# A change to a kernel

A Trainium2 kernel in Tile. Each change is traced through the code before it is run; then its result is given, and at the end why.

## The inputs

From the reference program:

~~~python
D_MODEL = 1024
BATCH = 1
SEQ = 2048
DEPTH = 1
CONV_WIDTH = 256
CONV_GROUPS = 4
DW_CONV_LEN = 31
GDN_HEADS = 4
GDN_HEAD_DIM = 64
GDN_WIDTH = GDN_HEADS * GDN_HEAD_DIM
GDN_SHORT_CONV = 4
GDN_CHUNK = 64
DIFF_HEADS = 4
DIFF_QK_DIM = 64
DIFF_V_DIM = 2 * DIFF_QK_DIM
DIFF_WIDTH = DIFF_HEADS * DIFF_V_DIM
MIX_WIDTH = CONV_WIDTH + GDN_WIDTH + DIFF_WIDTH
ATTN_BLOCK = 128
D_FF = -(-(8 * D_MODEL) // (3 * 256)) * 256
RMS_EPS = 1e-6
LN_EPS = 1e-5
IN_CONV = 2 * CONV_WIDTH
IN_GDN_QKV = 3 * GDN_WIDTH
IN_GDN_Z = GDN_WIDTH
IN_GDN_AB = 2 * GDN_HEADS
IN_DIFF_QK = DIFF_HEADS * 2 * DIFF_QK_DIM
IN_DIFF_V = DIFF_WIDTH
SPLIT_1 = IN_CONV
SPLIT_2 = SPLIT_1 + IN_GDN_QKV
SPLIT_3 = SPLIT_2 + IN_GDN_Z
SPLIT_4 = SPLIT_3 + IN_GDN_AB
SPLIT_5 = SPLIT_4 + IN_DIFF_QK
SPLIT_6 = SPLIT_5 + IN_DIFF_QK
IN_WIDTH = SPLIT_6 + IN_DIFF_V
kernel_name = 'hymba_style_conv_gdn_diffattn_block'
_first_inputs = setup_inputs
_narrow_inputs = setup_inputs
~~~

## The kernel

This version passes the check below. Parts that the changes do not touch are left out, as marked.

~~~python
from contextlib import ExitStack
import numpy as np
import concourse.bass as bass
import concourse.tile as tile
from concourse import mybir
from concourse.masks import make_identity
from concourse._compat import with_exitstack
F32 = mybir.dt.float32
F32R = mybir.dt.float32r
AF = mybir.ActivationFunctionType
ALU = mybir.AluOpType
AX = mybir.AxisListType
PSUM = bass.MemoryType.PSUM
DRAM = bass.MemoryType.DRAM
P = 128
S = 2048
D = 1024
KD = D // P
U = 512
NU = S // U
TU = U // P
IN_W = 3080
H = 4
C = 64
DFF = 2816
NF = DFF // P
WS = 1024
SLOPES = [2.0 ** (-2 * (i + 1)) for i in range(H)]
NEG = -1e30
COL_CONV = 0
COL_QKV = 512
COL_Z = 1280
COL_DQ = 1544
COL_DK = 2056
COL_DV = 2568
def bcast(ap, n):
    return ap.unsqueeze(len(ap.shape)).to_broadcast(list(ap.shape) + [n])
@with_exitstack
def body(ctx: ExitStack, tc: tile.TileContext, x, norm1_g, w_in, conv_dw_w, conv_dw_b,
         conv_ln_g, conv_ln_b, gdn_conv_w, gdn_a_log, gdn_dt_bias, gdn_norm_w, diff_lambda,
         diff_subln_w, w_out, norm2_g, w_ffn_in, w_ffn_out, final_norm_g, out, dbg=None):
    nc = tc.nc
    V, G, A, T = nc.vector, nc.gpsimd, nc.scalar, nc.tensor
    dbg = dbg or {}
    xf = x.rearrange("b s d -> (b s) d")
    of = out.rearrange("b s d -> (b s) d")
    dram = ctx.enter_context(tc.tile_pool(name="dram", bufs=1, space=DRAM))
    yT = dram.tile([D, S], F32, name="yT", tag="yT")
    qs = dram.tile([2, H, P, S], F32, name="qs", tag="qs")
    ks = dram.tile([2, H, P, S], F32, name="ks", tag="ks")
    vs = dram.tile([2, S, 512], F32, name="vs", tag="vs")
    xp = dram.tile([U, D], F32, name="xp", tag="xp")
    zd = dram.tile([S, 256], F32, name="zd", tag="zd")
    gL = [dram.tile([H, U, C], F32, name=f"gL{u}", tag=f"gL{u}") for u in range(NU)]
    gT = [dram.tile([2, 2, H, 8, 32, 32], F32, name=f"gT{u}", tag=f"gT{u}") for u in range(NU)]
    const = ctx.enter_context(tc.tile_pool(name="const", bufs=1))
    ident = const.tile([P, P], F32, name="ident", tag="ident")
    make_identity(nc, ident)
    def cst(shape, name):
        return const.tile(shape, F32, name=name, tag=name)
    nhalf = cst([P, 32], "nhalf")
    V.memset(nhalf, -0.5)
    magic = float(0x5F3759DF)
    def rsqrt_v(pool, name, x, n):
        y = pool.tile([P, n], F32, name=f"{name}y", tag=f"rsy{n}", bufs=1)
        t = pool.tile([P, n], F32, name=f"{name}t", tag=f"rst{n}", bufs=1)
        yi, ti = y.bitcast(mybir.dt.int32), t.bitcast(mybir.dt.int32)
        V.tensor_scalar(ti, x.bitcast(mybir.dt.int32), 1, None, op0=ALU.logical_shift_right)
        V.tensor_scalar(yi, ti, -1.0, magic, op0=ALU.mult, op1=ALU.add)
        for _ in range(3):
            V.scalar_tensor_tensor(t, y, -0.5, y, op0=ALU.mult, op1=ALU.mult)
            V.tensor_tensor(t, t, x, op=ALU.mult)
            V.scalar_tensor_tensor(y, t, 1.5, y, op0=ALU.add, op1=ALU.mult)
        return y
    def rsqrt(out_, in_, n):
        G.tensor_tensor(out_, in_, nhalf[:, :n], op=ALU.pow)
    wpool = ctx.enter_context(tc.tile_pool(name="wpool", bufs=1))
    wcount = [0]
    def hp(n=4000):
        return tc.high_priority(offset=n)
    split = {}
    def load_w(src, a, b, key=None):
        i = wcount[0]
        wcount[0] += 1
        n = a * b
        w = wpool.tile([P, 2, WS], F32R, name=f"wp{i}", tag="wp", bufs=3)
        if key in split:
            with hp():
                nc.sync.dma_start(w[:, :, :n].bitcast(F32), split[key])
        else:
            raw = wpool.tile([P, WS], F32, name=f"wr{i}", tag="wraw", bufs=2)
            with hp():
                nc.sync.dma_start(raw[:, :n].rearrange("p (a b) -> p a b", a=a), src)
                for q in (slice(0, n // 2), slice(n // 2, n)):
                    A.copy(w[:, 0, q], raw[:, q])
                    G.tensor_tensor(w[:, 1, q], raw[:, q], w[:, 0, q].bitcast(F32), op=ALU.subtract)
            if key is not None:
                d = split[key] = dram.tile([P, 2, n], F32, name=f"ws{i}", tag=f"ws{i}")
                nc.sync.dma_start(d, w[:, :, :n].bitcast(F32))
        return tuple(w[:, l, :n].rearrange("p (a b) -> p a b", a=a) for l in range(2))
    def w_in_pieces(c0, n):
        v = w_in[0].rearrange("(k p) c -> p k c", p=P)
        ks_ = ((0, 4), (4, 8)) if n <= 256 else ((0, 3), (3, 6), (6, 8))
        return [(a, load_w(v[:, a:b, c0:c0 + n], b - a, n, ("i", c0, a))) for a, b in ks_]
    def w_col_piece(w, c0):
        key = ("i", c0) if w is w_in else None
        return load_w(w[0].rearrange("(k p) c -> p k c", p=P)[:, :, c0:c0 + P], KD, P, key)
    def mm3(ps, lh, ll, rh, rl, start, stop):
        T.matmul(ps, lhsT=lh, rhs=rh, start=start, stop=False)
        T.matmul(ps, lhsT=lh, rhs=rl, start=False, stop=False)
        T.matmul(ps, lhsT=ll, rhs=rh, start=False, stop=stop)
    class Rot:
        def __init__(self, shape, dt, *slots):
            self.shape, self.dt, self.slots, self.i = shape, dt, list(slots), 0
        def add(self, *slots):
            self.i = len(self.slots)
            self.slots += slots
        def __call__(self, name, shape=None):
            pool, tag = self.slots[self.i % len(self.slots)]
            self.i += 1
            return pool.tile(self.shape if shape is None else shape, self.dt if shape is None else F32, name=name,
                             tag=tag, bufs=1)
    def slots(pool, tag, n):
        return [(pool, f"{tag}{i}") for i in range(n)]
    def bank(*b):
        return Rot([P, 512], F32, *b)
    class Views:
        def __init__(self, dt, *parts):
            self.dt, self.parts, self.i = dt, parts, 0
        def __call__(self, name):
            v = self.parts[self.i % len(self.parts)]
            self.i += 1
            return v if self.dt is F32 else v.bitcast(self.dt)
    gctx = ctx.enter_context(ExitStack())
    gd = gctx.enter_context(tc.tile_pool(name="gd", bufs=1, side="right"))
    ps_sc = gctx.enter_context(tc.tile_pool(name="ps_sc", bufs=1, space=PSUM, side="right"))
    ps_mm = ctx.enter_context(tc.tile_pool(name="ps_mm", bufs=1, space=PSUM))
    mmt = bank(*slots(ps_mm, "mm", 2))
    p1b = ctx.enter_context(tc.tile_pool(name="p1b", bufs=1))
    p1ctx = ExitStack()
    p1 = p1ctx.enter_context(tc.tile_pool(name="p1", bufs=1))
    p1bctx = ExitStack()
    ps_tp = p1bctx.enter_context(tc.tile_pool(name="ps_tp", bufs=2, space=PSUM))
    ps_ga = p1bctx.enter_context(tc.tile_pool(name="ps_ga", bufs=1, space=PSUM))
    ps_ca = p1bctx.enter_context(tc.tile_pool(name="ps_ca", bufs=1, space=PSUM))
    x0 = [p1b.tile([P, D], F32, name=f"x1_0_{tt}", tag=f"x1{tt}") for tt in range(2)]
    xq = gd.tile([P, 3, D], F32, name="x1_0_2", tag="qtok", bufs=2)
    x0 += [xq[:, i] for i in range(2)]
    g1b = xq[:, 2]
    g1r = p1.tile([KD, P], F32, name="g1r", tag="cc")
    with hp(20000):
        nc.sync.dma_start(x0[0], xf[0:P, :])
        nc.sync.dma_start(g1b, norm1_g.to_broadcast([P, D]))
    for tt in range(1, TU):
        with hp(20000 if tt == 1 else 3000):
            nc.sync.dma_start(x0[tt], xf[tt * P:(tt + 1) * P, :])
    nc.sync.dma_start(g1r, norm1_g.rearrange("o (k p) -> (o k) p", p=P))
    g1T = cst([P, KD], "g1T")
    stg = p1.tile([40, 256], F32, name="stg", tag="pr")
    nc.sync.dma_start(stg[0:31, 0:256], conv_dw_w[0])
# ... lines 161 to 163 left out
    stq = gd.tile([4, 768], F32, name="stq", tag="L")
# ... lines 165 to 167 left out
    nw = cst([P, 1], "nw")
    nc.sync.dma_start(nw[0:64, :], gdn_norm_w.rearrange("o e -> e o"), allow_slow_non_contiguous=True)
    nc.sync.dma_start(nw[64:128, :], gdn_norm_w.rearrange("o e -> e o"), allow_slow_non_contiguous=True)
    alog = cst([P, H], "alog")
    nc.sync.dma_start(alog, gdn_a_log.to_broadcast([P, H]))
    dtb = cst([P, H], "dtb")
    nc.sync.dma_start(dtb, gdn_dt_bias.to_broadcast([P, H]))
    nea = cst([P, H], "nea")
    A.activation(nea, alog, AF.Exp)
# ... lines 177 to 183 left out
    G.affine_select(triu, bones, pattern=[[1, P]], compare_op=ALU.is_ge, fill=0.0, base=0,
                    channel_multiplier=-1)
# ... lines 186 to 196 left out
    V.memset(Sbd, 0.0)
    X64 = cst([P, H, TU, C], "X64")
    V.memset(X64, 0.0)
    hist4 = cst([P, 6, 3], "hist4")
    V.memset(hist4, 0.0)
    hist30 = cst([P, 2, 30], "hist30")
    V.memset(hist30, 0.0)
    def tpt(name):
        return ps_tp.tile([P, 512], F32, name=name, tag="tp")
    def sct_(name):
        return ps_sc.tile([P, 512], F32, name=name, tag="sc")
    def ln1(u):
        xts = list(x0) if u == 0 else []
        for tt in range(TU if u else 0):
            xt = p1b.tile([P, D], F32, name=f"x1_{u}_{tt}", tag=f"x1{tt % 2}")
            nc.scalar.dma_start(xt, xf[u * U + tt * P:u * U + (tt + 1) * P, :])
            xts.append(xt)
        hts = [(p1, p1b)[u % 2 == 0].tile([P, 2, 4, U], F32R, name=f"ht{u}_{g}", tag=f"ht{g}") for g in range(2)]
        for tt in range(TU):
            xt = xts[tt]
            ss = p1.tile([P, 1], F32, name=f"nss{u}_{tt}", tag="nss", bufs=2)
            s2 = p1.tile([P, 2], F32, name=f"ns2{u}_{tt}", tag="ns2", bufs=2)
            for g in range(2):
                xg, sq = xt[:, g * 512:(g + 1) * 512], hts[g][:, 0, :, tt * P:(tt + 1) * P]
                if u == 0 and g == 1:
                    V.tensor_tensor_reduce(out=sq, in0=xg.rearrange("p (k t) -> p k t", k=4),
# ... lines 223 to 250 left out
    def x_tile8(ps, hts, piece):
        wh, wl = piece
        for k in range(KD):
            g, kk = k // 4, k % 4
            mm3(ps, wh[:, k, :], wl[:, k, :], hts[g][:, 0, kk, :], hts[g][:, 1, kk, :], k == 0, k == KD - 1)
    def y_tile(ps, hts, pieces, tt):
        ts_ = slice(tt * P, (tt + 1) * P)
        for k0, (wh, wl) in pieces:
            for i in range(wh.shape[1]):
                k = k0 + i
                g, kk = k // 4, k % 4
                mm3(ps, hts[g][:, 0, kk, ts_], hts[g][:, 1, kk, ts_], wh[:, i, :], wl[:, i, :], k == 0, k == KD - 1)
    def gdn_conv(u, ps, ft, qtok):
        ut = p1.tile([P, 3 + U], F32, name=f"ut{u}_{ft}", tag="ut", bufs=2)
# ... lines 265 to 268 left out
        c = p1.tile([P, U], F32, name=f"cc{u}_{ft}", tag="cc")
# ... lines 270 to 272 left out
        tp = tpt(f"gtp{u}_{ft}")
        A.activation(tp, c, AF.Tanh, scale=0.5)
        V.scalar_tensor_tensor(ut[:, 0:U], tp, 1.0, c, op0=ALU.add, op1=ALU.mult)
        for tt in range(TU):
            T.transpose(tp[:, tt * P:(tt + 1) * P], ut[:, tt * P:(tt + 1) * P], ident)
        A.copy(qtok[:, :, ft * P:(ft + 1) * P], tp.rearrange("p (t c) -> p t c", t=TU))
    def sm(u, name, n=16, bufs=1):
        return gd.tile([P, n], F32, name=f"{name}{u}", tag=name, bufs=bufs)
    def v3(t):
        return t.rearrange("p (t h) -> p t h", h=H)
    def gdn_gates(u, abt):
        aa, e, s, y, g, be = (sm(u, n) for n in ("aa", "se", "ssx", "sy", "sg", "be"))
# ... lines 285 to 287 left out
        V.tensor_tensor(ab_, ab_, aa, op=ALU.min)
# ... lines 289 to 291 left out
        V.tensor_tensor(s, s, e, op=ALU.mult)
        V.tensor_tensor(y, s, s, op=ALU.mult)
# ... lines 294 to 296 left out
        V.scalar_tensor_tensor(p, p, 1.0, s, op0=ALU.add, op1=ALU.mult)
        V.tensor_scalar_max(aa, aa, 0.0)
        V.scalar_tensor_tensor(p, p, 2.0, aa, op0=ALU.mult, op1=ALU.add)
        V.tensor_tensor(v3(g), v3(p), nea.unsqueeze(1).to_broadcast([P, TU, H]), op=ALU.mult)
        A.activation(v3(be), abt[:, :, 4:8], AF.Tanh, scale=0.5)
        V.tensor_scalar(be, be, 0.5, 0.5, op0=ALU.mult, op1=ALU.add)
# ... lines 303 to 305 left out
        tp = tpt(f"gcs{u}")
# ... lines 307 to 315 left out
        return dict(g=v3(g), be=v3(be), G=v3(Gc), E1=v3(E1), Ek=v3(Ek),
                    EGL=EGL.rearrange("p (t h c) -> p t h c", h=H, c=2))
    def gdn_decays(u, sc):
        L = sc["L"] = gd.tile([P, H, TU, C], F32, name=f"L{u}", tag="L")
        QKT = sc["QKT"] = gd.tile([P, H, TU, C], F32, name=f"Q{u}", tag="QKT", bufs=2)
        def m4(m):
            return m.unsqueeze(1).unsqueeze(1).to_broadcast([P, 2, H, C])
        for t0 in range(0, TU, 2):
            t2 = slice(t0, t0 + 2)
            tg = gd.tile([P, 2, H, C], F32, name=f"tg{u}_{t0}", tag="dd")
            V.tensor_tensor(tg, m4(mT), bcast(sc["g"][:, t2, :], C), op=ALU.mult)
            gr = ps_ga.tile([P, 512], F32, name=f"gr{u}_{t0}", tag="ga")
            T.matmul(gr, lhsT=bones, rhs=tg.rearrange("p t h c -> p (t h c)"), start=True, stop=True)
            bm = gd.tile([P, 2, H, C], F32, name=f"bm{u}_{t0}", tag="tg")
            G.tensor_tensor(bm, m4(mN), bcast(sc["be"][:, t2, :], C), op=ALU.mult)
            Lt, Qt = (d_[:, :, t2, :].rearrange("p h t c -> p t h c") for d_ in (L, QKT))
            V.tensor_tensor(Qt, gr.rearrange("p (t h c) -> p t h c", t=2, h=H), bcast(sc["G"][:, t2, :], C),
                            op=ALU.subtract)
# ... lines 334 to 339 left out
    def gdn_scales(u, qtok, sc):
        ss = gd.tile([P, TU, 8], F32, name=f"gss{u}", tag="gss")
        for tt in range(TU):
# ... lines 343 to 355 left out
        V.tensor_tensor(c2[:, :, 4:8], sc["be"], sc["E1"], op=ALU.mult)
        V.tensor_tensor(c2[:, :, 4:8], c2[:, :, 4:8], rk, op=ALU.mult)
        V.tensor_tensor(c3[:, :, 0:4], sc["Ek"], rk, op=ALU.mult)
        V.tensor_scalar_mul(c3[:, :, 4:8], sc["be"], -0.5)
        sc.update(c1=c1, c2=c2, c3=c3)
    def gdn_unit(u, qtok, sc):
        L, QKT = sc["L"], sc["QKT"]
        def qkh(tt):
            return qtok[:, tt, 0:512].rearrange("p (h d) -> p h d", d=C)
        for tt in range(TU):
            pr = p1.tile([P, 8, C], F32, name=f"pr{u}_{tt}", tag="pr")
            V.tensor_tensor(pr, qkh(tt), bcast(sc["c1"][:, tt, :], C), op=ALU.mult)
            kq1 = p1.tile([P, 2, 2, P], F32, name=f"kq1_{u}_{tt}", tag="kq1")
# ... lines 369 to 374 left out
            for hp in range(2):
                kk = ps_ga.tile([P, 512], F32, name=f"kk{u}_{tt}_{hp}", tag="ga")
# ... lines 377 to 386 left out
        Lg = gd.tile([64, 32, 32], F32, name=f"Lg{u}", tag="Lg")
        Tt = gd.tile([64, 32, 32], F32, name=f"Tt{u}", tag="Tt")
# ... lines 389 to 393 left out
        for j in range(31):
            n = 31 - j
            tm = gd.tile([64, 256], F32, name=f"tm{u}_{j}", tag="tg")
# ... lines 397 to 403 left out
        T1 = gd.tile([P, H, TU, 32], F32, name=f"T1_{u}", tag="Lg")
# ... lines 405 to 419 left out
        ys = gd.tile([P, TU * H, 32], F32, name=f"ys{u}", tag="dd")
        for r0 in (0, 64):
            A.copy(ys[r0:r0 + 32], yp[r0:r0 + 32, :].rearrange("p (h x) -> p h x", x=32))
        wp = sct_(f"wp{u}")
# ... lines 424 to 431 left out
        def scan_in(tt):
            pg_ = gd.tile([P, 8, C], F32, name=f"prg{u}_{tt}", tag="prg")
            V.tensor_tensor(pg_, qkh(tt), bcast(sc["c2"][:, tt, :], C), op=ALU.mult)
            kdv = gd.tile([P, 8, C], F32, name=f"kd{u}_{tt}", tag="kd", bufs=2)
            G.tensor_tensor(kdv, qtok[:, tt, 256:768].rearrange("p (h d) -> p h d", d=C),
                            bcast(sc["c3"][:, tt, :], C), op=ALU.mult)
            WQ = gd.tile([P, 2, 256], F32, name=f"kq2_{u}_{tt}", tag="kq2", bufs=2)
            zr = gd.tile([P, 256], F32, name=f"zr{u}_{tt}", tag="zr", bufs=2)
            nc.scalar.dma_start(zr, zd[u * U + tt * P:u * U + (tt + 1) * P, :])
            return pg_, kdv, WQ, zr
        def scan_tr(tt, ch, pg_, WQ, ps):
            cs = slice(ch * C, ch * C + C)
            for h in range(H):
                T.matmul(ps[h % 2 * C:h % 2 * C + C, 256 + h // 2 * C:256 + h // 2 * C + C], lhsT=pg_[cs, 4 + h, :],
                         rhs=X64[cs, h, tt, :], start=True, stop=True, skip_group_check=True)
            T.transpose(ps[:, 384:512], pg_[:, 2 * ch:2 * ch + 2, :].rearrange("p h d -> p (h d)"), ident)
            A.copy(WQ[:, ch, :], ps[:, 256:512])
# ... lines 449 to 451 left out
        for tt in range(TU):
            _, kdv, WQ, zr = nin
            op = ps_sc.tile([P, 512], F32, name=f"op{u}_{tt}", tag="o")
            for ch in range(2):
# ... lines 456 to 467 left out
                vn = gd.tile([P, 256], F32, name=f"vn{u}_{tt}_{ch}", tag="vn")
# ... lines 469 to 484 left out
            os_ = gd.tile([P, H, C], F32, name=f"os{u}_{tt}", tag="os")
# ... lines 486 to 488 left out
            so = gd.tile([P, H], F32, name=f"so{u}_{tt}", tag="so")
# ... lines 490 to 494 left out
            tp = ps_sc.tile([P, 512], F32, name=f"ot{u}_{tt}", tag="o")
# ... lines 496 to 498 left out
            yg = gd.tile([P, 2, P], F32, name=f"yg{u}_{tt}", tag="yg", bufs=2)
# ... lines 500 to 502 left out
    def conv_taps(u, hc):
        acc2 = gd.tile([P, 2, U], F32, name=f"ca{u}", tag="ca")
        for ct in range(2):
            acc = ps_ca.tile([P, U], F32, name=f"cp{u}_{ct}", tag="cp")
            for j in range(31):
                w, hj = cwT[:, ct, j:j + 1], hc[:, ct, j:j + U]
                if j == 0:
                    V.tensor_scalar(acc, hj, w, cwT[:, ct, 31:32], op0=ALU.mult, op1=ALU.add)
                else:
                    V.scalar_tensor_tensor(acc2[:, ct, :] if j == 30 else acc, hj, w, acc, op0=ALU.mult, op1=ALU.add)
        return acc2
    def conv_ln(u, acc2):
        def pst(name):
            return (tpt if u < NU - 1 else mmt)(name)
        for tt in range(TU):
# ... lines 518 to 521 left out
            st = gd.tile([P, 6], F32, name=f"cst{u}_{tt}", tag="cst", bufs=2)
            V.bn_stats(st, tp[:, 0:256])
            mv = gd.tile([P, 2], F32, name=f"cmv{u}_{tt}", tag="cmv", bufs=2)
            V.bn_aggr(mv, st)
            rs_ = gd.tile([P, 1], F32, name=f"crs{u}_{tt}", tag="crs", bufs=2)
            V.tensor_scalar_add(rs_, mv[:, 1:2], 1e-5)
            rsqrt(rs_, rs_, 1)
            xn = gd.tile([P, 256], F32, name=f"cxn{u}_{tt}", tag="cxn", bufs=2)
# ... lines 530 to 535 left out
        for ct in range(2):
            yl = acc2[:, ct, :]
            ty = gd.tile([P, U], F32, name=f"cy{u}_{ct}", tag="cm", bufs=CMB)
# ... lines 539 to 541 left out
    CMB = 1
    HT = {0: ln1(0)}
    tp = tpt("tpg")
# ... lines 545 to 547 left out
        tp = tpt(f"tpc{ct}")
        T.transpose(tp[:, 0:34], stg[0:34, ct * P:(ct + 1) * P], ident[0:34, 0:34])
        V.tensor_copy(cwT[:, ct, :], tp[:, 0:34])
    tp = tpt("tpq")
    for ft in range(6):
# ... lines 553 to 556 left out
    QT, SC = {}, {}
    DP = 500
    PB = (1, 5)
    GP = 500
    CP = 1000
    SP = 6000
    def gdn_in(u):
        hts = HT[u]
        pc = w_in_pieces(COL_Z, 264)
        abt = gd.tile([P, TU, 8], F32, name=f"abt{u}", tag="abt")
        for tt in range(TU):
            ps = mmt(f"mz{u}_{tt}")
            y_tile(ps[:, 0:264], hts, pc, tt)
            zs = gd.tile([P, 256], F32, name=f"zs{u}_{tt}", tag="zs", bufs=2)
# ... lines 571 to 579 left out
        qtok = QT[u] = gd.tile([P, TU, 768], F32, name=f"qtok{u}", tag="qtok", bufs=2)
        for ft in range(6):
# ... lines 582 to 588 left out
    def conv_in(u):
        hts = HT[u]
        hc = gd.tile([P, 2, 30 + U], F32, name=f"hc{u}", tag="hc")
# ... lines 592 to 604 left out
    def attn_qk(u):
        hts, tok = HT[u], slice(u * U, (u + 1) * U)
        for (col, dst, scl) in ((COL_DQ, qs, 0.125), (COL_DK, ks, 1.0)):
            for h in range(H):
# ... lines 609 to 611 left out
                qh = p1.tile([P, U], F32R, name=f"qh{u}_{col}_{h}", tag="qe", bufs=QEB)
                ql = p1.tile([P, U], F32R, name=f"ql{u}_{col}_{h}", tag="qe", bufs=QEB)
# ... lines 614 to 622 left out
    def attn_v(u):
        hts = HT[u]
        for gi_ in range(2):
            pc = w_in_pieces(COL_DV + 256 * gi_, 256)
            for t2 in range(0, TU, 2):
# ... lines 628 to 630 left out
                qe = [p1.tile([P, 2, 256], F32R, name=f"ve{u}_{gi_}_{t2}_{l}", tag="qe", bufs=QEB) for l in range(2)]
# ... lines 632 to 639 left out
    QEB = 2
# ... lines 641 to 645 left out
    lv = gd.tile([P, 4, C], F32, name="lv", tag="os")
    nc.sync.dma_start(lv.rearrange("p a b -> p (a b)"),
                      diff_lambda.rearrange("o a b -> o (a b)").to_broadcast([P, 4 * C]))
    lp = gd.tile([P, 2, C], F32, name="lp", tag="vn")
    V.tensor_tensor(lp, lv[:, 0::2, :], lv[:, 1::2, :], op=ALU.mult)
    le = cst([P, 2], "le")
    V.tensor_reduce(le, lp, axis=AX.X, op=ALU.add)
# ... lines 653 to 655 left out
    def dists(n):
        t = AT["dm"](f"dm{n}")
        G.iota(t, pattern=[[1, n]], base=-(n - P), channel_multiplier=-1, allow_small_or_imprecise_dtypes=True)
        G.affine_select(t, t, pattern=[[-1, n]], compare_op=ALU.is_ge, fill=NEG, base=n - P, channel_multiplier=1)
        return t
    def attn_scores(h, i, c, qq, kt_, ls, sps):
        W = (i + 1) * P
# ... lines 663 to 698 left out
    def attn_pair(h, j, qq, kt_, vt):
        ptile = []
        ls = AT["ls"](f"ls{h}_{j}")
        for b_, i in enumerate((2 * j, 2 * j + 1)):
            W = (i + 1) * P
# ... lines 704 to 755 left out
        on = AT["on"](f"on{h}_{j}")
# ... lines 757 to 760 left out
        G.tensor_tensor(so, so, l2, op=ALU.add)
# ... lines 762 to 764 left out
        t2 = tot(f"t2{h}_{j}")
# ... lines 766 to 787 left out
    def load_q(h, j):
        qq = []
        for c in range(2):
            q = AT["qq"](f"qq{h}_{j}_{c}")
            for r in range(2):
                nc.sync.dma_start(q[r * C:r * C + C].bitcast(F32),
                                  qs[:, h, c * C:c * C + C, j * 256:(j + 1) * 256].rearrange("l p t -> p l t"))
            qq.append(q)
        return qq
    def attn_unit(u):
        for h in range(H):
            kts, vts = load_kv(h, u)
            for j in (2 * u, 2 * u + 1):
                f = yield from attn_pair(h, j, load_q(h, j), kts, vts)
                yield from attn_finish(*f)
    def run(gen):
        while True:
            try:
                next(gen)
            except StopIteration as e:
                return e.value
    def f3(t):
        return t.rearrange("p (l t) -> p l t", l=2)
    def f4(t):
        return t.rearrange("p (l t c) -> p l t c", l=2, t=4)
    def cut(t, n, m):
        return [t[:, i * n:(i + 1) * n] for i in range(m)]
    def small(take):
        return {n: take(w, m) for n, w, m in (("ls", 4, 4), ("mx", 6, 6), ("rl", 1, 4), ("aso", 2, 2), ("al2", 2, 2))}
    AT = {}
    HALF = U
    CV = {}
    for step in ("I0 C0 G0 V0 N1 K0 L0 I1 G1 N2 C1 L1 K1 V1 I2 G2 C2 N3 K2 I3 G3 L2 C3 V2 A0 K3 V3 L3").split():
# ... lines 821 to 825 left out
        elif what == "G":
            with hp(GP):
                gdn_unit(u, QT[u], SC[u])
        elif what == "K":
# ... lines 830 to 836 left out
        else:
            p1bctx.close()
            ps0 = ctx.enter_context(tc.tile_pool(name="ps0", bufs=1, space=PSUM, reuse_waits="tile"))
            b0 = slots(ps0, "b0", 4)
            sct, ptt, tot, pot = (bank(b) for b in b0)
            E0, W0 = (p1b.tile([P, 4096], F32, name=f"arena{g}", tag=f"ht{g}") for g in range(2))
            X0, X1 = (p1b.tile([P, D], F32, name=f"arenx{g}", tag=f"x1{g}") for g in range(2))
            Ep, Wp = cut(E0, 1024, 4), cut(W0, 1024, 4)
            Eq = [e[:, 512:1024] for e in Ep]
            AT.update(e0=Views(F32, *(e[:, 0:512] for e in Ep)), dm=Views(F32, Eq[0]), ob=Views(F32, *cut(Eq[1], 256, 2)),
                      e1=Views(F32, *Eq[2:4]), on=Views(F32, *(f3(c_) for c_ in cut(X0[:, 0:512], 256, 2))),
                      vv=Views(F32R, f4(Wp[0])), kk=Views(F32R, *cut(Wp[1], 512, 2)), pp=Views(F32R, f3(Wp[2])),
                      qq=Views(F32R, *(f3(c_) for c_ in cut(Wp[3], 512, 2) + cut(X1, 512, 2))))
            so_ = [0]
            def take(w, m):
                o = so_[0]
                so_[0] += w * m
                vs_ = cut(X0[:, 512 + o:], w, m)
                return Views(F32, *([v.rearrange("p (a b) -> p a b", a=2) for v in vs_] if w == 4 else vs_))
            AT.update(small(take))
            dm = dists(U)
            run(attn_unit(0))
    p1ctx.close()
    if dbg.get("stop") == 1:
# ... lines 861 to 866 left out
    at = p2ctx.enter_context(tc.tile_pool(name="at", bufs=1, reuse_waits="tile"))
    sct, ptt, pot = bank(b0[0], b0[2]), bank(b0[1], (ps_mm, "mm0")), bank(b0[3])
    tot = ptt
    HALF = 1024
    X1 = p1b.tile([P, D], F32, name="arenx2", tag="x11")
    AT.update(e0=Views(F32, *Ep), e1=Views(F32, X0, X1), vv=Views(F32R, *(f4(w) for w in Wp)),
              kk=Rot([P, HALF], F32R, *slots(at, "kk", 4)), qq=Rot([P, 2, 256], F32R, *slots(at, "qq", 4)),
              pp=Rot([P, 2, 512], F32R, *slots(at, "pp", 2)), dm=Rot([P, S], F32, (at, "dm")),
              ob=Rot([P, 256], F32, *slots(at, "ob", 2)), on=Rot([P, 2, P], F32, *slots(at, "on", 2)))
    sn = iter(range(9))
    AT.update(small(lambda w, m: Rot([P, 2, 2] if w == 4 else [P, w], F32, *slots(at, f"sm{next(sn)}", m))))
    dm = dists(S)
    q0 = gd.tile([P, 3, 2, U], F32R, name="hy012", tag="qtok", bufs=2)
    hy = [q0[:, k] for k in range(3)] + [gd.tile([P, 2, U], F32R, name="hy3", tag="QKT", bufs=2)]
    hx = Rot([P, U], F32, (gd, "Tt"), (gd, "Lg"), (gd, "L"))
    hyr = Rot([P, U], F32, (gd, "dd"), (gd, "tg"))
    hp1 = bank((ps_mm, "mm1"))
    for k in range(4):
        yr = hyr(f"hyr{k}")
        nc.sync.dma_start(yr, yT[k * P:(k + 1) * P, 0:U])
        A.copy(hy[k][:, 0], yr)
        G.tensor_tensor(hy[k][:, 1], yr, hy[k][:, 0].bitcast(F32), op=ALU.subtract)
    for hf in range(2):
        cs = slice(hf * 512, hf * 512 + 512)
        pcs = [load_w(w_out[0, e2 * 256:(e2 + 1) * 256, cs].rearrange("(k p) c -> p k c", p=P), 2, 512)
               for e2 in range(2)]
        for tt in range(TU):
            xt = hx(f"hx{hf}_{tt}")
            nc.sync.dma_start(xt, xf[tt * P:(tt + 1) * P, cs])
            ps = hp1(f"hp{hf}_{tt}")
            for k in range(4):
                wh, wl = pcs[k // 2]
                ts_ = slice(tt * P, (tt + 1) * P)
                mm3(ps, hy[k][:, 0, ts_], hy[k][:, 1, ts_], wh[:, k % 2, :], wl[:, k % 2, :], k == 0, k == 3)
            V.tensor_tensor(xt, xt, ps, op=ALU.add)
            nc.sync.dma_start(xp[tt * P:(tt + 1) * P, cs], xt)
    gctx.close()
    p3ctx = ctx.enter_context(ExitStack())
    pa = p3ctx.enter_context(tc.tile_pool(name="pa", bufs=1, side="right", reuse_waits="tile"))
    psr = p3ctx.enter_context(tc.tile_pool(name="psr", bufs=1, space=PSUM, side="right", reuse_waits="tile"))
    br = slots(psr, "br", 2) + [(ps_mm, "mm1")]
    gut, dnt, t3t = bank(br[2], br[0]), bank(br[1]), bank(br[2], *br[0:2])
    ytt = Rot([P, 2, 4, U], F32R, *slots(pa, "h3", 2))
    h3t = Rot([P, 2, 4, U], F32R, *slots(pa, "h3", 2))
    x2t = Rot([P, D], F32, *slots(pa, "x2", 4))
    xnt = Rot([P, D], F32, *slots(pa, "xn", 2))
    yrt = Rot([P, U], F32, *slots(pa, "yr", 2))
    ftt = Rot([P, U], F32, *slots(pa, "ft", 2))
    act = Rot([P, 2, U], F32R, *slots(pa, "ac", 4))
    sqj = Rot([P, U], F32, (pa, "sqj"))
    def gain(name, g):
        t = act(name, [P, D])
        nc.sync.dma_start(t, g.to_broadcast([P, D]))
        return t
    def half_square(xt, hf, s2):
        jk = sqj("sqj")
        A.activation(jk, xt[:, hf * 512:(hf + 1) * 512], AF.Square, accum_out=s2[:, hf:hf + 1])
    def row_rsqrt(s2):
        ss = s2[:, 0:1]
        V.tensor_scalar(ss, ss, s2[:, 1:2], 1.0 / D, op0=ALU.add, op1=ALU.mult)
        V.tensor_scalar_add(ss, ss, 1e-6)
        rsqrt(ss, ss, 1)
        return ss
    def norm2(u, x2, s2s, hts, t3t):
        g2b = gain(f"g2b{u}", norm2_g)
        for tt in range(TU):
            xt = x2[tt]
            xn = xnt(f"x3n{u}_{tt}")
            ss = row_rsqrt(s2s[tt])
            for g in range(2):
                cs = slice(g * 512, g * 512 + 512)
                V.scalar_tensor_tensor(xn[:, cs], xt[:, cs], ss, g2b[:, cs], op0=ALU.mult, op1=ALU.mult)
                yield 0.43
                tp = t3t(f"x3t{u}_{tt}_{g}")
                for k in range(4):
                    T.transpose(tp[:, k * P:(k + 1) * P], xn[:, (4 * g + k) * P:(4 * g + k + 1) * P], ident)
                tv = tp.rearrange("p (k t) -> p k t", k=4)
                hv = hts[g][:, 0, :, tt * P:(tt + 1) * P]
                lv_ = hts[g][:, 1, :, tt * P:(tt + 1) * P]
                A.copy(hv, tv)
                V.tensor_tensor(lv_, tv, hv.bitcast(F32), op=ALU.subtract)
    def load_unit(u):
        yts = []
        for g in range(1 if u == 0 else 0, 2):
            yt = ytt(f"yt{u}_{g}")
            for k in range(4):
                yr = yrt(f"yr{u}_{g}_{k}")
                nc.sync.dma_start(yr, yT[(g * 4 + k) * P:(g * 4 + k + 1) * P, u * U:(u + 1) * U])
                A.copy(yt[:, 0, k, :], yr)
                G.tensor_tensor(yt[:, 1, k, :], yr, yt[:, 0, k, :].bitcast(F32), op=ALU.subtract)
            yts.append(yt)
        x2 = []
        for tt in range(TU):
            xt = x2t(f"x2_{u}_{tt}")
            nc.sync.dma_start(xt, xp[tt * P:(tt + 1) * P, :] if u == 0 else xf[u * U + tt * P:u * U + (tt + 1) * P, :])
            x2.append(xt)
        return yts, x2
    def out_proj(u, yts, x2, s2s, na):
        es = range(2 if u == 0 else 0, 4)
        for hf in range(2):
            for t0 in range(0, TU, na):
                pss = [gut(f"po3_{u}_{hf}_{tt}") for tt in range(t0, t0 + na)]
                for e2 in es:
                    wh, wl = load_w(w_out[0, e2 * 256:(e2 + 1) * 256, hf * 512:(hf + 1) * 512].rearrange(
                        "(k p) c -> p k c", p=P), 2, 512)
                    yt = yts[e2 // 2 - es[0] // 2]
                    for tt in range(t0, t0 + na):
                        for k in range(2):
                            kk = (e2 % 2) * 2 + k
                            ts_ = slice(tt * P, (tt + 1) * P)
                            yield 0.65
                            mm3(pss[tt - t0], yt[:, 0, kk, ts_], yt[:, 1, kk, ts_], wh[:, k, :],
                                wl[:, k, :], e2 == es[0] and k == 0, e2 == 3 and k == 1)
                for tt in range(t0, t0 + na):
                    xs_ = x2[tt][:, hf * 512:(hf + 1) * 512]
                    V.tensor_tensor(xs_, xs_, pss[tt - t0], op=ALU.add)
                    half_square(x2[tt], hf, s2s[tt])
    def x_tile8g(ps, hts, piece):
        wh, wl = piece
        for k in range(KD):
            yield 0.65
            g, kk = k // 4, k % 4
            mm3(ps, wh[:, k, :], wl[:, k, :], hts[g][:, 0, kk, :], hts[g][:, 1, kk, :], k == 0, k == KD - 1)
    def up(u, hts, f0, nf):
        acts = []
        for f in range(f0, f0 + nf):
            pg = gut(f"pg{u}_{f}")
            yield from x_tile8g(pg, hts, w_col_piece(w_ffn_in, f * P))
            pu = gut(f"pu{u}_{f}")
            yield from x_tile8g(pu, hts, w_col_piece(w_ffn_in, DFF + f * P))
            t_ = ftt(f"ft{u}_{f}")
            A.activation(t_, pg, AF.Tanh, scale=0.5)
            V.scalar_tensor_tensor(t_, t_, 1.0, pg, op0=ALU.add, op1=ALU.mult)
            V.scalar_tensor_tensor(t_, t_, 0.5, pu, op0=ALU.mult, op1=ALU.mult)
            ac = act(f"ac{u}_{f}")
            A.copy(ac[:, 0], t_)
            V.tensor_tensor(ac[:, 1], t_, ac[:, 0].bitcast(F32), op=ALU.subtract)
            acts.append(ac)
        return acts
    def w_down(f0, nf, hf):
        return [load_w(w_ffn_out[0, r0 * P:r0 * P + 256, hf * 512:(hf + 1) * 512].rearrange("(k p) c -> p k c", p=P), 2, 512)
                for r0 in range(f0, f0 + nf, 2)]
    def down(u, x2, acts, f0, nf, pcs, hf, tt):
        pd = dnt(f"pd{u}_{f0}_{hf}_{tt}")
        ts_ = slice(tt * P, (tt + 1) * P)
        for f in range(nf):
            yield 0.65
            wh, wl = pcs[f // 2]
            mm3(pd, acts[f][:, 0, ts_], acts[f][:, 1, ts_], wh[:, f % 2, :], wl[:, f % 2, :], f == 0, f == nf - 1)
        xs_ = x2[tt][:, hf * 512:(hf + 1) * 512]
        V.tensor_tensor(xs_, xs_, pd, op=ALU.add)
    def final(u, xt, tt, fgb):
        xo = xnt(f"xo{u}_{tt}")
        s2 = pa.tile([P, 2], F32, name=f"xos{u}_{tt}", tag="nss", bufs=4)
        for hf in range(2):
            half_square(xt, hf, s2)
        V.scalar_tensor_tensor(xo, xt, row_rsqrt(s2), fgb, op0=ALU.mult, op1=ALU.mult)
        nc.sync.dma_start(of[u * U + tt * P:u * U + (tt + 1) * P, :], xo)
    def last_final(xt, tt, fgb, downs):
        xo = xnt(f"xo{NU - 1}_{tt}")
        s2 = pa.tile([P, 2], F32, name=f"xos{NU - 1}_{tt}", tag="nss", bufs=4)
        cs = [slice(0, 512), slice(512, 1024)]
        for hf in range(2):
            run(downs[hf])
            half_square(xt, hf, s2)
            if hf == 0:
                V.tensor_tensor(xo[:, cs[0]], xt[:, cs[0]], fgb[:, cs[0]], op=ALU.mult)
        ss = row_rsqrt(s2)
        A.activation(xo[:, cs[0]], xo[:, cs[0]], AF.Copy, scale=ss)
        V.scalar_tensor_tensor(xo[:, cs[1]], xt[:, cs[1]], ss, fgb[:, cs[1]], op0=ALU.mult, op1=ALU.mult)
        r0 = (NU - 1) * U + tt * P
        for hf in range(2):
            nc.sync.dma_start(of[r0:r0 + P, cs[hf]], xo[:, cs[hf]])
    def start_unit(u, na, t3t):
        yts, x2 = load_unit(u)
        s2s = [pa.tile([P, 2], F32, name=f"x3s{u}_{tt}", tag="nss", bufs=4) for tt in range(TU)]
        yield from out_proj(u, yts, x2, s2s, na)
        hts = [h3t(f"h3_{u}_{g}") for g in range(2)]
        yield from norm2(u, x2, s2s, hts, t3t)
        return x2, hts
    def down_all(u, x2, acts, f0, nf):
        for hf in range(2):
            pcs = w_down(f0, nf, hf)
            for tt in range(TU):
                yield from down(u, x2, acts, f0, nf, pcs, hf, tt)
    def fin_gain(u):
        return gain(f"fgb{u}", final_norm_g.rearrange("(o d) -> o d", o=1))
    for u in range(1, NU):
        run(attn_unit(u))
    fgb = None
    x2, hts = run(start_unit(0, 2, t3t))
    for u in range(NU):
        last = u == NU - 1
        f0, ahead = 0, []
        sizes = [4, 4, 4, 4, 4, 2] if last else [2, 4, 4, 4, 4, 4]
        for gi_, nf in enumerate(sizes):
            if (u, gi_) == PB:
                p2ctx.close()
                pb = p3ctx.enter_context(tc.tile_pool(name="pb", bufs=1, reuse_waits="tile"))
                gut.add(b0[1], (ps_mm, "mm0"))
                dnt.add(b0[3])
                ytt = Rot([P, 2, 4, U], F32R, (p1b, "ht0"), (p1b, "ht1"))
                x2t.add(*slots(pb, "x2", 4))
                xnt.add((p1b, "x10"), (p1b, "x11"))
                yrt.add(*slots(pb, "yr", 2))
                act.add(*slots(pb, "ac", 4))
                t3t = bank(b0[0], b0[2])
                fgb = pb.tile([P, D], F32, name="fgb", tag="fgb")
                nc.sync.dma_start(fgb, final_norm_g.rearrange("(o d) -> o d", o=1).to_broadcast([P, D]))
            acts = ahead + run(up(u, hts, f0 + len(ahead), nf - len(ahead)))
            ahead = []
            if gi_ < len(sizes) - 1:
                if fgb is not None:
                    ahead = run(up(u, hts, f0 + nf, 1))
                run(down_all(u, x2, acts, f0, nf))
                f0 += nf
        if last:
            pcs = [w_down(f0, nf, hf) for hf in range(2)]
            for tt in range(TU):
                last_final(x2[tt], tt, fgb, [down(u, x2, acts, f0, nf, pcs[hf], hf, tt) for hf in range(2)])
        else:
            if fgb is not None:
                nxt = run(start_unit(u + 1, TU, t3t))
            run(down_all(u, x2, acts, f0, nf))
            fg = fin_gain(u) if fgb is None else fgb
            for tt in range(TU):
                final(u, x2[tt], tt, fg)
            x2, hts = nxt if fgb is not None else run(start_unit(u + 1, 2, t3t))
_INS = ['x', 'norm1_g', 'w_in', 'conv_dw_w', 'conv_dw_b', 'conv_ln_g', 'conv_ln_b', 'gdn_conv_w', 'gdn_a_log',
        'gdn_dt_bias', 'gdn_norm_w', 'diff_lambda', 'diff_subln_w', 'w_out', 'norm2_g', 'w_ffn_in', 'w_ffn_out',
        'final_norm_g']
def kernel(**inputs):
    import concourse.bacc as bacc
    from concourse.bass_utils import run_bass_kernel_spmd
    nc = bacc.Bacc("TRN2", target_bir_lowering=False, num_devices=1)
    arrays, args = {}, []
    for name in _INS:
        a = np.ascontiguousarray(inputs[name])
        arrays[f"in_{name}_dram"] = a
        args.append(nc.dram_tensor(f"in_{name}_dram", a.shape, mybir.dt.from_np(a.dtype), kind="ExternalInput").ap())
    args.append(nc.dram_tensor("out_0_dram", (1, S, D), F32, kind="ExternalOutput").ap())
    with tile.TileContext(nc, schedule_with_timeline_sim=True) as tc:
        body(tc, *args)
    r = run_bass_kernel_spmd(nc, [arrays], core_ids=[0])
    return r.results[0]["out_0_dram"]
~~~

## The check

Each version is built for the chip and then run in the instruction-level simulator with its race detector on. The run must end, and the outputs must be finite and agree with the reference within bounds. A version can fail by a data race, a semaphore race, a deadlock, NaN or inf, wrong values, a read of memory that it has not written, or a refusal by the build. The simulator fills memory that was never written with NaN and refuses most reads of bytes that still belong to an earlier tile. Tile gives a tile its slot at its first write; tiles of one tag take their slots in the order in which the code first writes them, while other ready work may be reordered; a deadlock over slots is found when the kernel is built.

## Change 1, to the kernel above

~~~diff
--- before.py
+++ after.py
@@ -50,6 +50,8 @@
     ks = dram.tile([2, H, P, S], F32, name="ks", tag="ks")
     vs = dram.tile([2, S, 512], F32, name="vs", tag="vs")
     xp = dram.tile([U, D], F32, name="xp", tag="xp")
+    xr = dram.tile([2, U, D], F32, name="xr", tag="xr")
+    ad = dram.tile([2, NF, P, 2, U], F32, name="ad", tag="ad")
     zd = dram.tile([S, 256], F32, name="zd", tag="zd")
     gL = [dram.tile([H, U, C], F32, name=f"gL{u}", tag=f"gL{u}") for u in range(NU)]
     gT = [dram.tile([2, 2, H, 8, 32, 32], F32, name=f"gT{u}", tag=f"gT{u}") for u in range(NU)]
@@ -79,11 +81,16 @@
     def hp(n=4000):
         return tc.high_priority(offset=n)
     split = {}
-    def load_w(src, a, b, key=None):
+    def split_w(wh, wl, raw):
+        with hp():
+            A.copy(wh, raw)
+            G.tensor_tensor(wl, raw, wh.bitcast(F32), op=ALU.subtract)
+    def load_w(src, a, b, key=None, w=None):
         i = wcount[0]
         wcount[0] += 1
         n = a * b
-        w = wpool.tile([P, 2, WS], F32R, name=f"wp{i}", tag="wp", bufs=3)
+        if w is None:
+            w = wpool.tile([P, 2, WS], F32R, name=f"wp{i}", tag="wp", bufs=3)
         if key in split:
             with hp():
                 nc.sync.dma_start(w[:, :, :n].bitcast(F32), split[key])
@@ -126,7 +133,10 @@
         return Rot([P, 512], F32, *b)
     class Views:
         def __init__(self, dt, *parts):
-            self.dt, self.parts, self.i = dt, parts, 0
+            self.dt, self.parts, self.i = dt, list(parts), 0
+        def add(self, *parts):
+            self.i = len(self.parts)
+            self.parts += parts
         def __call__(self, name):
             v = self.parts[self.i % len(self.parts)]
             self.i += 1
@@ -908,14 +918,16 @@
     gut, dnt, t3t = bank(br[2], br[0]), bank(br[1]), bank(br[2], *br[0:2])
     ytt = Rot([P, 2, 4, U], F32R, *slots(pa, "h3", 2))
     h3t = Rot([P, 2, 4, U], F32R, *slots(pa, "h3", 2))
-    x2t = Rot([P, D], F32, *slots(pa, "x2", 4))
+    x2A = pa.tile([P, 4096], F32, name="x2A", tag="x2A")
+    x2t = Views(F32, *cut(x2A, D, 4))
     xnt = Rot([P, D], F32, *slots(pa, "xn", 2))
     yrt = Rot([P, U], F32, *slots(pa, "yr", 2))
     ftt = Rot([P, U], F32, *slots(pa, "ft", 2))
-    act = Rot([P, 2, U], F32R, *slots(pa, "ac", 4))
+    acA = pa.tile([P, 4096], F32, name="acA", tag="acA")
+    act = Views(F32R, *(f3(c_) for c_ in cut(acA, D, 4)))
     sqj = Rot([P, U], F32, (pa, "sqj"))
     def gain(name, g):
-        t = act(name, [P, D])
+        t = act(name).bitcast(F32).rearrange("p l t -> p (l t)")
         nc.sync.dma_start(t, g.to_broadcast([P, D]))
         return t
     def half_square(xt, hf, s2):
@@ -1055,10 +1067,9 @@
         run(attn_unit(u))
     fgb = None
     x2, hts = run(start_unit(0, 2, t3t))
-    for u in range(NU):
-        last = u == NU - 1
+    for u in range(2):
         f0, ahead = 0, []
-        sizes = [4, 4, 4, 4, 4, 2] if last else [2, 4, 4, 4, 4, 4]
+        sizes = [2, 4, 4, 4, 4, 4]
         for gi_, nf in enumerate(sizes):
             if (u, gi_) == PB:
                 p2ctx.close()
@@ -1066,10 +1077,12 @@
                 gut.add(b0[1], (ps_mm, "mm0"))
                 dnt.add(b0[3])
                 ytt = Rot([P, 2, 4, U], F32R, (p1b, "ht0"), (p1b, "ht1"))
-                x2t.add(*slots(pb, "x2", 4))
+                x2B = pb.tile([P, 4096], F32, name="x2B", tag="x2B")
+                x2t.add(*cut(x2B, D, 4))
                 xnt.add((p1b, "x10"), (p1b, "x11"))
                 yrt.add(*slots(pb, "yr", 2))
-                act.add(*slots(pb, "ac", 4))
+                acB = pb.tile([P, 4096], F32, name="acB", tag="acB")
+                act.add(*(f3(c_) for c_ in cut(acB, D, 4)))
                 t3t = bank(b0[0], b0[2])
                 fgb = pb.tile([P, D], F32, name="fgb", tag="fgb")
                 nc.sync.dma_start(fgb, final_norm_g.rearrange("(o d) -> o d", o=1).to_broadcast([P, D]))
@@ -1080,18 +1093,175 @@
                     ahead = run(up(u, hts, f0 + nf, 1))
                 run(down_all(u, x2, acts, f0, nf))
                 f0 += nf
-        if last:
-            pcs = [w_down(f0, nf, hf) for hf in range(2)]
-            for tt in range(TU):
-                last_final(x2[tt], tt, fgb, [down(u, x2, acts, f0, nf, pcs[hf], hf, tt) for hf in range(2)])
-        else:
-            if fgb is not None:
-                nxt = run(start_unit(u + 1, TU, t3t))
+        if u == 0:
             run(down_all(u, x2, acts, f0, nf))
-            fg = fin_gain(u) if fgb is None else fgb
+            fg = fin_gain(u)
             for tt in range(TU):
                 final(u, x2[tt], tt, fg)
-            x2, hts = nxt if fgb is not None else run(start_unit(u + 1, 2, t3t))
+            x2, hts = run(start_unit(u + 1, 2, t3t))
+    def keep(s_, x2s):
+        for tt in range(TU):
+            nc.sync.dma_start(xr[s_, tt * P:(tt + 1) * P, :], x2s[tt])
+    x2n, hts = run(start_unit(2, TU, t3t))
+    keep(0, x2n)
+    x2t.i = 4
+    yts, x2n = load_unit(3)
+    s2s = [pa.tile([P, 2], F32, name=f"x3s3_{tt}", tag="nss", bufs=4) for tt in range(TU)]
+    run(out_proj(3, yts, x2n, s2s, 2))
+    keep(1, x2n)
+    g2b = const.tile([P, D], F32, name="g2b3", tag="X64")
+    nc.sync.dma_start(g2b, norm2_g.to_broadcast([P, D]))
+    run(down_all(1, x2, acts, f0, nf))
+    for tt in range(TU):
+        final(1, x2[tt], tt, fgb)
+    B11, B21 = hts
+    T1, T2, B22 = (f4(t).bitcast(F32R) for t in (acA, acB, x2A))
+    T3, T4 = (p1b.tile([P, 2, 4, U], F32R, name=f"T{3 + g}", tag=f"ht{g}") for g in range(2))
+    def two(t):
+        return t.rearrange("p (k t) -> p k t", k=4)
+    def operands(tt):
+        ts_ = slice(tt * P, (tt + 1) * P)
+        xt, xn = x2n[tt], xnt(f"x3n3_{tt}")
+        ss = row_rsqrt(s2s[tt])
+        tv = []
+        for g in range(2):
+            cs = slice(g * 512, g * 512 + 512)
+            V.scalar_tensor_tensor(xn[:, cs], xt[:, cs], ss, g2b[:, cs], op0=ALU.mult, op1=ALU.mult)
+            tp = t3t(f"x3t3_{tt}_{g}")
+            for k in range(4):
+                T.transpose(tp[:, k * P:(k + 1) * P], xn[:, (4 * g + k) * P:(4 * g + k + 1) * P], ident)
+            tv.append(two(tp))
+        def part(op, l):
+            return op[:, l, :, ts_]
+        def halves(op, t, eng):
+            A.copy(part(op, 0), t)
+            eng.tensor_tensor(part(op, 1), t, part(op, 0).bitcast(F32), op=ALU.subtract)
+        t1, t2, t3, t4 = (two(yrt(f"t{i}_{tt}")) for i in range(1, 5))
+        V.tensor_tensor(t1, tv[0], part(B11, 0).bitcast(F32), op=ALU.subtract)
+        V.tensor_tensor(t1, t1, part(B11, 1).bitcast(F32), op=ALU.subtract)
+        halves(T1, t1, G)
+        A.copy(t3, tv[0])
+        V.tensor_tensor(t3, tv[1], t3, op=ALU.subtract)
+        halves(B22, tv[1], V)
+        V.tensor_tensor(t2, tv[1], t1, op=ALU.subtract)
+        halves(T2, t2, G)
+        halves(T3, t3, V)
+        V.tensor_tensor(t4, part(B21, 0).bitcast(F32), t2, op=ALU.subtract)
+        V.tensor_tensor(t4, t4, part(B21, 1).bitcast(F32), op=ALU.add)
+        halves(T4, t4, G)
+    with hp(1500):
+        for tt in range(TU):
+            operands(tt)
+    w3 = [wpool.tile([P, 2, WS], F32R, name=f"w3_{i}", tag="wp", bufs=3) for i in range(3)]
+    wslot = Views(F32R, *(w[:, :, q:q + 512] for w in w3 for q in (0, 512)))
+    uraw = Rot([P, WS], F32, (p1b, "x10"), (p1b, "x11"))
+    vw = const.tile([P, 2, U], F32, name="vw", tag="X64")
+    upb = bank(br[2], br[0], b0[1], (ps_mm, "mm0"), br[1], b0[3])
+    stage = Views(F32R, *(f3(c_) for c_ in cut(x2B, D, 4)))
+    def block(src):
+        w = wslot("w")
+        split_w(w[:, 0], w[:, 1], src)
+        return w
+    def prod(ps, w, op, start, stop):
+        for k in range(4):
+            wh, wl = (w[:, l, k * P:(k + 1) * P] for l in range(2))
+            for i, (a, b) in enumerate(((wh, 0), (wh, 1), (wl, 0))):
+                T.matmul(ps, lhsT=a, rhs=op[:, b, k, :], start=start and k == 0 and i == 0,
+                         stop=stop and k == 3 and i == 2, skip_group_check=True)
+    def pair_raw(f):
+        raws = []
+        for c0, t in ((f * P, wpool.tile([P, WS], F32, name=f"rg{f}", tag="wraw", bufs=2)), (DFF + f * P, uraw(f"ru{f}"))):
+            with hp():
+                nc.sync.dma_start(t.rearrange("p (k c) -> p k c", k=KD),
+                                  w_ffn_in[0].rearrange("(k p) c -> p k c", p=P)[:, :, c0:c0 + P])
+            raws.append(t)
+        return raws
+    def first(f):
+        rg, ru = pair_raw(f)
+        a_ = upb(f"pA{f}")
+        prod(a_, block(rg[:, 0:512]), B11, True, False)
+        tmp = xnt2(f"a1c{f}")
+        a1 = tmp[:, 0:512]
+        A.copy(a1, a_)
+        prod(a_, block(rg[:, 512:1024]), B21, False, True)
+        return rg, ru, a_, tmp
+    xnt2 = Rot([P, D], F32, *slots(pa, "xn", 2))
+    def swiglu(s_, f, g, p_):
+        t_ = ftt(f"ft{s_}_{f}")
+        A.activation(t_, g, AF.Tanh, scale=0.5)
+        V.scalar_tensor_tensor(t_, t_, 1.0, g, op0=ALU.add, op1=ALU.mult)
+        V.scalar_tensor_tensor(t_, t_, 0.5, p_, op0=ALU.mult, op1=ALU.mult)
+        ac = stage(f"as{s_}_{f}")
+        A.copy(ac[:, 0], t_)
+        V.tensor_tensor(ac[:, 1], t_, ac[:, 0].bitcast(F32), op=ALU.subtract)
+        nc.sync.dma_start(ad[s_, f], ac.bitcast(F32))
+    nxt = first(0)
+    for f in range(NF):
+        rg, ru, a_, tmp = nxt
+        a1, c21 = tmp[:, 0:512], tmp[:, 512:1024]
+        v, w_ = vw[:, 0], vw[:, 1]
+        s1, s2_, s3, s4 = (yrt(f"s{i}_{f}") for i in range(1, 5))
+        g1, g2, u1, u2 = rg[:, 0:512], rg[:, 512:1024], ru[:, 0:512], ru[:, 512:1024]
+        with hp():
+            V.tensor_tensor(s1, u1, u2, op=ALU.add)
+            V.tensor_tensor(s2_, s1, g1, op=ALU.subtract)
+            V.tensor_tensor(s3, g1, u1, op=ALU.subtract)
+            V.tensor_tensor(s4, g2, s2_, op=ALU.subtract)
+        b_, d_ = upb(f"pB{f}"), upb(f"pD{f}")
+        prod(b_, block(s2_), T2, True, False)
+        V.tensor_tensor(v, a1, b_, op=ALU.add)
+        prod(d_, block(s1), T1, True, False)
+        prod(b_, block(s3), T3, False, False)
+        V.tensor_tensor(w_, a1, b_, op=ALU.add)
+        V.tensor_tensor(w_, w_, d_, op=ALU.add)
+        if f < NF - 1:
+            nxt = first(f + 1)
+        prod(d_, block(s4), B22, False, True)
+        V.tensor_tensor(v, v, d_, op=ALU.add)
+        prod(b_, block(u2), T4, False, True)
+        V.tensor_tensor(c21, a1, b_, op=ALU.add)
+        swiglu(1, f, v, w_)
+        swiglu(0, f, a_, c21)
+    all8 = bank(b0[0], b0[2], br[2], br[0], b0[1], (ps_mm, "mm0"), br[1], b0[3])
+    hw = [h.bitcast(F32).rearrange("p l k t -> p (l k t)").rearrange("p (q l n) -> p q l n", q=2, l=2) for h in hts]
+    wtail = [h[:, q].bitcast(F32R) for h in hw for q in range(2)]
+    x2t.i = 0
+    for s_ in range(2):
+        u = 2 + s_
+        x2 = []
+        for tt in range(TU):
+            xt = x2t(f"x2d{u}_{tt}")
+            nc.sync.dma_start(xt, xr[s_, tt * P:(tt + 1) * P, :])
+            x2.append(xt)
+        pd = [[all8(f"pd{u}_{hf}_{tt}") for tt in range(TU)] for hf in range(2)]
+        late = []
+        for f in range(NF):
+            i = f if s_ == 0 else f - (NF - 4)
+            ac = act(f"ad{s_}_{f}")
+            nc.sync.dma_start(ac.bitcast(F32), ad[s_, f])
+            wh, wl = load_w(w_ffn_out[0, f * P:(f + 1) * P, :].rearrange("p (a b) -> p a b", a=2), 2, 512,
+                            w=wtail[i] if 0 <= i < 4 else None)
+            if s_ and f >= NF - 4:
+                late.append((f, ac, wh, wl))
+                continue
+            for tt in range(TU):
+                for hf in range(2):
+                    ts_ = slice(tt * P, (tt + 1) * P)
+                    mm3(pd[hf][tt], ac[:, 0, ts_], ac[:, 1, ts_], wh[:, hf, :], wl[:, hf, :], f == 0, f == NF - 1)
+        def down_end(tt, hf):
+            ts_ = slice(tt * P, (tt + 1) * P)
+            for f, ac, wh, wl in late:
+                yield 0
+                mm3(pd[hf][tt], ac[:, 0, ts_], ac[:, 1, ts_], wh[:, hf, :], wl[:, hf, :], False, f == NF - 1)
+            xs_ = x2[tt][:, hf * 512:(hf + 1) * 512]
+            V.tensor_tensor(xs_, xs_, pd[hf][tt], op=ALU.add)
+        for tt in range(TU):
+            if s_ == 0:
+                for hf in range(2):
+                    run(down_end(tt, hf))
+                final(u, x2[tt], tt, fgb)
+            else:
+                last_final(x2[tt], tt, fgb, [down_end(tt, hf) for hf in range(2)])
 _INS = ['x', 'norm1_g', 'w_in', 'conv_dw_w', 'conv_dw_b', 'conv_ln_g', 'conv_ln_b', 'gdn_conv_w', 'gdn_a_log',
         'gdn_dt_bias', 'gdn_norm_w', 'diff_lambda', 'diff_subln_w', 'w_out', 'norm2_g', 'w_ffn_in', 'w_ffn_out',
         'final_norm_g']
~~~

### Trace

1. The diff in order.
- `xr` [2,512,1024] and `ad` [2,22,128,2,512] are added in DRAM.
- `split_w` is added, and `load_w` gains an optional `w`.
- `Views` gets `add`, with the index rule that `Rot` has.
- `x2t` and `act` become views of one tile each, `x2A` and `acA` in `pa`. After `PB`, `x2B` and `acB` in `pb` join them. `gain` takes a flattened `act` view.
- The unit loop stops at 2, with sizes [2,4,4,4,4,4].
- Unit 1's end now holds `start_unit(2)`, `keep(0)`, `load_unit(3)`, `out_proj(3)`, `keep(1)`, `g2b3` on tag `X64`, `down_all(1)` and four `final(1)`. After them comes `operands`, which forms T1 to T4 and B22.
- A seven-product loop over 22 column blocks uses tags `wp`, `wraw`, `x10`, `x11`, `xn0`, `xn1`, `yr`, `X64` and six PSUM banks.
- A down loop for units 2 and 3 uses eight banks, `ad`, `xr` and `wtail` in the `h3` tiles.

2. Arithmetic. Is the product scheme the right one? A11=g1, A12=g2, A21=u1, A22=u2. B11 and B21 are unit 2's halves; B12 and B22 are unit 3's.
- The code has s1=u1+u2, s2_=s1-g1, s3=g1-u1, s4=g2-s2_, and t1=B12-B11, t2=B22-t1, t3=B22-B12, t4=B21-t2.
- C11 = g1·B11+g2·B21 sits in `a_`. `v` = a1+s2_·t2, plus d (s1·t1+s4·B22), gives unit 3's gate.
- `w_` = a1+s2_·t2+s3·t3+s1·t1 gives unit 3's up value. `c21` = a1+s2_·t2+s3·t3+u2·t4, with t4's sign already flipped, gives unit 2's up value.
- `swiglu(1, f, v, w_)` and `swiglu(0, f, a_, c21)` match these.

3. Views. At `PB`, (u,gi)=(1,5), `x2t.add` sets i=4, so `start_unit(2)` loads into `x2B`; unit 1's rows stay in `x2A`. `x2t.i = 4` sends unit 3's rows to `x2B` again, after `keep(0, x2n)` has read them; both are accesses of one tracked tile, so the new load waits. `act.add` sets i=4: unit 1's last four activations take `acB`, and unit 2's `g2b2` takes `acA` part 0. Unit 1's pending `down_all` operands are not overwritten.

4. Engine legality. `G` in `halves` reads `t1`, `t2`, `t4`, which are SBUF `yrt` tiles; PSUM sources go through `V`. Each V instruction here has at most one PSUM tensor input: `V.tensor_tensor(t3, tv[1], t3, ...)` follows `A.copy(t3, tv[0])`, and `a1` was copied to SBUF. The Trainium skill's PSUM page allows one PSUM input to VectorE and none to GpSimd, so this closes.

5. PSUM in the loop. `upb` has six banks. `pA0` takes index 0, `pB0` 1, `pD0` 2, `pA1` 3, `pB1` 4, `pD1` 5, `pA2` 0. `pA0` is last read in iteration 0's `swiglu(0, 0, ...)`, while `pA2` is allocated in iteration 1. Bank reuse goes forward. `prod` has `start` only at k=0, i=0 of a bank's first product, and each bank holds one group, so the later products add.

6. Slots in the loop. `rg{f}` has two `wraw` buffers; `rg1` is requested while `rg0` may still be live, and `rg2` only after all of `rg0`'s readers in code order. `ru{f}` alternates `x10` and `x11`, and `a1c{f}` alternates `xn0` and `xn1`, with the same distance of two. `w3` takes all three `wp` slots, and no `load_w` runs until the loop ends. These close.

7. The statistics tag. What is live on `nss`, `bufs=4` in `pa`? Three groups use it around the new code:
- `x3s2_0..3` in `start_unit(2)`, last read in its `norm2`;
- `s2s = [pa.tile([P, 2], F32, name=f"x3s3_{tt}", tag="nss", bufs=4) for tt in range(TU)]`, first written by `half_square` inside `run(out_proj(3, ...))`;
- `xos1_0..3` in `final(1, x2[tt], tt, fgb)`, written by `half_square(xt, hf, s2)`.

The `x3s3` tiles are read for the last time in `operands`: `ss = row_rsqrt(s2s[tt])`, then `V.scalar_tensor_tensor(xn[:, cs], xt[:, cs], ss, g2b[:, cs], ...)`. The code places `operands` after all four `final(1)` calls. After `out_proj(3)` the four `nss` slots hold `x3s3_0..3`, so `xos1_0` is a fifth tile.

8. Can reordering free a slot? `row_rsqrt(s2s[0])` alone needs nothing of `final(1)`, so it may run early. The release of `x3s3_0` also needs both `scalar_tensor_tensor` reads of `ss`, and these write `xn = xnt("x3n3_0")`. So the question is where `x3n3_0` lies.

`xnt` has slots xn0, xn1, x10, x11; `add` set i=2. The four `x3n2` tiles take x10, x11, xn0, xn1. Then `xo1_0..3` take x10, x11, xn0, xn1, and `x3n3_0..3` take the same four in that order. Each of these tags has `bufs=1`.

9. Following the cycle.
- `xos1_0` needs an `nss` slot, so some `x3s3_t` must be released.
- `x3s3_t` is released only after `x3n3_t` is written from `ss`.
- `x3n3_t` needs its tag's single slot, where the code first writes `xo1_t` before it. The tiles of one tag are first written in code order, so `xo1_t` must come first and be released.
- `xo1_t` is written by `V.scalar_tensor_tensor(xo, xt, row_rsqrt(s2), fgb, ...)`, which needs `xos1_t`.
- `xos1_t` is at or behind `xos1_0` in the `nss` order, and that one has no slot.

For t=0 the loop is xos1_0 → x3s3_0 → x3n3_0 → xo1_0 → xos1_0. For t=1 to 3 the chain also ends at `xos1_0`. `hp(1500)` changes only priority and opens no edge.

10. Does an earlier version of the order hide a fifth slot? In the removed code, `start_unit(u + 1, ...)` ran `norm2` inside itself, so the statistics were consumed before `final(u)` asked for `nss`. The new code splits the norm off for unit 3 and leaves `bufs=4`. The finding stands.

11. Remaining places. `X64` goes from the GDN tile to `g2b3` and then `vw`, all 4 KiB, each after the former's printed readers. `all8` names eight distinct banks. `wtail` reuses the `h3` tiles after the product loop. `late` holds f=18 to 21 in four `wtail` parts, and eight `act` parts suffice. `ad` and `xr` are written before they are read. Some `gdn_unit` lines are left out, but none of the four links above is among them.

12. Forecast: the arithmetic holds, but the slot cycle between `nss` and the `xnt` tags is present on every schedule, and it should be met when slots are assigned at build time. No other printed fault comes before it. A deadlock is expected.

Verdict before the run: it deadlocks (chance of passing: 5 in 100).

### Result

The version deadlocked.

~~~text
DeadlockException: Deadlock detected!
Tile xos1_0_19821 (needed by I-19823, InstActivation from kernel.py::935) is waiting for a slot of tag 'nss' of pool 'pa' (bufs=4); all of that tag's slots are held by x3s3_0_19334, x3s3_1_19335, x3s3_2_19336, x3s3_3_19337.
Tile rg2_20242 (needed by I-20244, InstDMACopy from kernel.py::1175) is waiting for a slot of tag 'wraw' of pool 'wpool' (bufs=2); all of that tag's slots are held by rg0_20018, rg1_20108.
If the tiles on a line above must be live at the same time, raise bufs= for their tag or give some of them another tag.
  line 1278, in kernel: with tile.TileContext(nc, schedule_with_timeline_sim=True) as tc:
~~~

## Why change 1 failed

Another version passed the same check. Against the failing version:

~~~diff
--- before.py
+++ after.py
@@ -927,7 +927,7 @@
     act = Views(F32R, *(f3(c_) for c_ in cut(acA, D, 4)))
     sqj = Rot([P, U], F32, (pa, "sqj"))
     def gain(name, g):
-        t = act(name).bitcast(F32).rearrange("p l t -> p (l t)")
+        t = const.tile([P, D], F32, name=name, tag="X64")
         nc.sync.dma_start(t, g.to_broadcast([P, D]))
         return t
     def half_square(xt, hf, s2):
@@ -1106,16 +1106,16 @@
     keep(0, x2n)
     x2t.i = 4
     yts, x2n = load_unit(3)
-    s2s = [pa.tile([P, 2], F32, name=f"x3s3_{tt}", tag="nss", bufs=4) for tt in range(TU)]
+    s2s = [pa.tile([P, 2], F32, name=f"x3s3_{tt}", tag="ns3", bufs=4) for tt in range(TU)]
     run(out_proj(3, yts, x2n, s2s, 2))
     keep(1, x2n)
-    g2b = const.tile([P, D], F32, name="g2b3", tag="X64")
-    nc.sync.dma_start(g2b, norm2_g.to_broadcast([P, D]))
+    g2b = gain("g2b3", norm2_g)
     run(down_all(1, x2, acts, f0, nf))
     for tt in range(TU):
         final(1, x2[tt], tt, fgb)
     B11, B21 = hts
-    T1, T2, B22 = (f4(t).bitcast(F32R) for t in (acA, acB, x2A))
+    T1, T2 = (f4(t).bitcast(F32R) for t in (acA, acB))
+    B22 = pa.tile([P, 2, 4, U], F32R, name="B22", tag="x2A")
     T3, T4 = (p1b.tile([P, 2, 4, U], F32R, name=f"T{3 + g}", tag=f"ht{g}") for g in range(2))
     def two(t):
         return t.rearrange("p (k t) -> p k t", k=4)
@@ -1225,7 +1225,8 @@
     all8 = bank(b0[0], b0[2], br[2], br[0], b0[1], (ps_mm, "mm0"), br[1], b0[3])
     hw = [h.bitcast(F32).rearrange("p l k t -> p (l k t)").rearrange("p (q l n) -> p q l n", q=2, l=2) for h in hts]
     wtail = [h[:, q].bitcast(F32R) for h in hw for q in range(2)]
-    x2t.i = 0
+    x2C = pa.tile([P, 4096], F32, name="x2C", tag="x2A")
+    x2t = Views(F32, *cut(x2C, D, 4), *cut(x2B, D, 4))
     for s_ in range(2):
         u = 2 + s_
         x2 = []
~~~

The message names `nss`: `xos1_0` waits while `x3s3_0` to `x3s3_3` hold all four slots. Three printed facts close a loop.

- The `x3s3` tiles are first written in `run(out_proj(3, yts, x2n, s2s, 2))`. Their last readers are the `V.scalar_tensor_tensor(xn[:, cs], xt[:, cs], ss, ...)` writes in `operands`, placed after all four `final(1, ...)` calls.
- `xnt` has four single-buffer tags, and its index is 2 after `add`. `x3n2`, `xo1` and `x3n3` each take `x10, x11, xn0, xn1`, so `x3n3_t` follows `xo1_t` in one slot.
- `xo1_t` needs `row_rsqrt(s2)`, hence `xos1_t`, which stands at or behind `xos1_0`.

The rule, from the check's text, is that tiles of one tag are first written in code order. Priority therefore cannot let `x3n3_0` pass `xo1_0`. The wait of `rg2` on `rg0` and `rg1` is likely downstream: among their readers, those that form `s2_`, `s3` and `s4` write `yr` tiles queued behind the ones of `operands`.

The repair's `tag="ns3", bufs=4` removes the link from `xos1_0` to `x3s3`, which cures the cycle. In the kernel before the change, `norm2` always ran inside `start_unit`, so one unit's statistics were finished with before another group needed `nss`.

On a chip. The build stops while the instructions are being ordered, so no program exists and nothing reaches a chip.

The trace in hindsight. The forecast was right, and by the right cause: steps 7 to 9 name the waiting tile, its four holders and the links through `xnt`. Step 10 is too wide: statistics "were consumed before `final(u)` asked for `nss`" is true for u=1 and 2. At u=0 `fgb` is still None, so `final(0)` ran before `start_unit(1)`. The finding is unaffected. Step 6 closed `rg2`'s reuse by code order; that order is correct, and `rg2` likely appears in the message because the earlier loop blocks the readers of `rg0` and `rg1`. The result settles step 8's doubt about early release. No deciding step rested on left-out lines.

To carry over. When a change moves the last read of a group of tiles past another user of the same tag, count the tag's slots, then follow what the late reader writes: if its own output tag queues behind that other user, no scheduling order frees the slot.
